# A change to a kernel

A Trainium2 kernel in Tile. Each change is traced through the code before it is run; then its result is given, and at the end why.

## The inputs

From the reference program:

~~~python
D_MODEL = 1024
BATCH = 1
SEQ = 1024
DEPTH = 2
PLE_DIM = 256
EPS = 1e-6
MLA_HEADS = 4
MLA_Q_RANK = 384
MLA_KV_RANK = 256
MLA_NOPE = 128
MLA_ROPE = 64
MLA_V = 128
MLA_WIDTH = MLA_HEADS * MLA_V
ROPE_THETA = 10000.0
Q_BLOCK = 128
GLA_HEADS = 4
GLA_DK = 64
GLA_DV = 128
GLA_WIDTH = GLA_HEADS * GLA_DV
GLA_GATE_RANK = 16
GLA_TAU = 16.0
GLA_CHUNK = 64
D_MIX = MLA_WIDTH + GLA_WIDTH
IN_SPLITS = (
    MLA_Q_RANK,
    MLA_KV_RANK,
    MLA_ROPE,
    MLA_WIDTH,
    GLA_HEADS * GLA_DK,
    GLA_HEADS * GLA_DK,
    GLA_WIDTH,
    GLA_GATE_RANK,
    GLA_GATE_RANK,
    GLA_WIDTH,
)
D_IN = sum(IN_SPLITS)
kernel_name = "hymba_mla_gla_bidir_encoder"
_drawn_inputs = setup_inputs
def setup_inputs(seed: int = 0) -> dict:
    key = jax.random.key(seed)
    ks = jax.random.split(key, 24)
    nrm = lambda k, shape, fan_in: jax.random.normal(k, shape, jnp.float32) * fan_in ** -0.5
    gain = lambda k, shape: 1.0 + 0.02 * jax.random.normal(k, shape, jnp.float32)
    L = DEPTH
    x = jax.random.normal(ks[0], (BATCH, SEQ, D_MODEL), jnp.float32)
    p = jax.random.normal(ks[1], (DEPTH, BATCH, SEQ, PLE_DIM), jnp.float32)
    offs = jax.random.randint(ks[2], (BATCH, 1), 0, 1024, dtype=jnp.int32)
    positions = offs + jnp.arange(SEQ, dtype=jnp.int32)[None, :]
    return {
        "x": x,
        "p": p,
        "positions": positions,
        "ln_mix": gain(ks[3], (L, D_MODEL)),
        "w_in": nrm(ks[4], (L, D_MODEL, D_IN), D_MODEL),
        "mla_q_norm": gain(ks[5], (L, MLA_Q_RANK)),
        "w_uq": nrm(ks[6], (L, MLA_Q_RANK, MLA_HEADS * (MLA_NOPE + MLA_ROPE)), MLA_Q_RANK),
        "mla_kv_norm": gain(ks[7], (L, MLA_KV_RANK)),
        "w_ukv": nrm(ks[8], (L, MLA_KV_RANK, MLA_HEADS * (MLA_NOPE + MLA_V)), MLA_KV_RANK),
        "gla_w_gate_fwd": nrm(ks[9], (L, GLA_GATE_RANK, GLA_HEADS * GLA_DK), GLA_GATE_RANK),
        "gla_b_gate_fwd": 0.1 * jax.random.normal(ks[10], (L, GLA_HEADS * GLA_DK), jnp.float32),
        "gla_w_gate_bwd": nrm(ks[11], (L, GLA_GATE_RANK, GLA_HEADS * GLA_DK), GLA_GATE_RANK),
        "gla_b_gate_bwd": 0.1 * jax.random.normal(ks[12], (L, GLA_HEADS * GLA_DK), jnp.float32),
        "gla_out_norm": gain(ks[13], (L, GLA_DV)),
        "w_out": nrm(ks[14], (L, D_MIX, D_MODEL), D_MIX),
        "ple_norm": gain(ks[15], (L, D_MODEL)),
        "w_ple_gate": nrm(ks[16], (L, D_MODEL, D_MODEL), D_MODEL),
        "w_ple_proj": nrm(ks[17], (L, PLE_DIM, D_MODEL), PLE_DIM),
        "final_norm": gain(ks[18], (D_MODEL,)),
    }
def setup_inputs(seed=0):
    import zlib
    import numpy as np
    out = dict(_drawn_inputs(seed))
    spreads = {}
    factors = {'ln_mix': 2.869,
     'mla_q_norm': 8.0,
     'mla_kv_norm': 8.0,
     'gla_b_gate_fwd': 3.733,
     'gla_b_gate_bwd': 3.884,
     'gla_out_norm': 5.47,
     'ple_norm': 195.749,
     'final_norm': 24.372}
    for name, (base, spread) in spreads.items():
        noise = np.random.default_rng([zlib.crc32(name.encode()), seed]).standard_normal(out[name].shape)
        drawn = base * np.exp(spread * noise) if base else spread * noise
        out[name] = __import__('jax').numpy.asarray(drawn.astype(out[name].dtype))
    for name, factor in factors.items():
        out[name] = (out[name] * factor).astype(out[name].dtype)
    return out
~~~

## The kernel

This version passes the check below. Parts that the changes do not touch are left out, as marked.

~~~python
from contextlib import ExitStack
import numpy as np
import concourse.bass as bass
import concourse.tile as tile
from concourse import mybir
from concourse._compat import with_exitstack
from concourse.masks import make_identity
F32 = mybir.dt.float32
F32R = mybir.dt.float32r
I32 = mybir.dt.int32
U32 = mybir.dt.uint32
AF = mybir.ActivationFunctionType
ALU = mybir.AluOpType
AX = mybir.AxisListType
PSUM = bass.MemoryType.PSUM
P = 128
S = 1024
D = 1024
DEPTH = 2
HC = 512
EPS = 1e-6
NH = 4
CH = 64
NCH = S // CH
TAU = 16.0
SCALE = 192.0 ** -0.5
T_SMALL, T_GQ, T_GK, T_GV, T_CKV, T_CQ, T_GG, T_GA = 0, 1, 3, 5, 9, 11, 14, 18
N_IN = 22
V_LN, V_QN, V_KVN, V_ON, V_PN, V_BG, V_LAYER = 0, 8, 11, 13, 14, 22, 26
V_FIN = DEPTH * V_LAYER
V_INV = V_FIN + 8
NV = V_INV + 1
@with_exitstack
def hybrid_encoder(ctx: ExitStack, tc: tile.TileContext, xT, pT, pos, vecs, w_in, wq, wk, wv,
# ... lines 35 to 37 left out
    cp = ctx.enter_context(tc.tile_pool(name="const", bufs=1))
    wp = ctx.enter_context(tc.tile_pool(name="wp", bufs=2))
    mp = ctx.enter_context(tc.tile_pool(name="mp", bufs=10))
    sp = ctx.enter_context(tc.tile_pool(name="sp", bufs=3))
    pp = ctx.enter_context(tc.tile_pool(name="pp", bufs=2, space=PSUM))
    def dram(shape, name):
        return tc.dram_tile(shape, F32, name=name)
    ident = cp.tile([P, P], F32, name="ident")
    make_identity(nc, ident)
    ones = cp.tile([P, 1], F32, name="ones")
    nc.vector.memset(ones, 1.0)
    ones_r = cp.tile([P, P], F32R, name="ones_r")
    nc.vector.memset(ones_r.bitcast(F32), 1.0)
    mask_f = cp.tile([P, P], F32, name="mask_f")
    mask_b = cp.tile([P, P], F32, name="mask_b")
# ... lines 53 to 58 left out
    vec = cp.tile([P, NV], F32, name="vec")
    nc.sync.dma_start(vec, vecs)
    def bank2(tag="mm"):
        return pp.tile([P, 2, HC], F32, tag=tag, name="ps")
    def flat(t):
        return t.rearrange("p a b -> p (a b)")
    def st(shape=(P, S), dt=F32, name="st"):
        return sp.tile(list(shape), dt, tag="st", name=name)
    def mt(dt=F32, shape=(P, S), name="mt"):
        return mp.tile(list(shape), dt, tag="m", name=name)
    def dump(name, ap):
        if name in dbg:
            nc.sync.dma_start(dbg[name], ap)
    def split(hi, lo, src):
        nc.scalar.activation(hi, src, AF.Copy)
        nc.vector.tensor_tensor(lo, src, hi.bitcast(F32), op=ALU.subtract)
    def split_gain(hi, lo, src, g):
        nc.scalar.activation(hi, src, AF.Copy, scale=g)
        nc.vector.scalar_tensor_tensor(lo, src, g, hi.bitcast(F32), op0=ALU.mult, op1=ALU.subtract)
    def load_split(src, n):
        raw = wp.tile([P, HC], F32, tag="wr", name="wr", bufs=2)
        hi = wp.tile([P, HC], F32R, tag="wh", name="wh", bufs=3)
        lo = wp.tile([P, HC], F32R, tag="wl", name="wl", bufs=3)
        nc.sync.dma_start(raw[:, :n], src)
        split(hi[:, :n], lo[:, :n], raw[:, :n])
        return hi, lo
    def load_w8(src):
        ops = []
        for half in range(2):
            hi, lo = load_split(src[:, half * HC:(half + 1) * HC], HC)
            ops += [(hi[:, k * P:(k + 1) * P], lo[:, k * P:(k + 1) * P]) for k in range(4)]
        return ops
    def mm3(ps, ws, xs):
        n = len(ws)
        for i, ((wh, wl), (xh, xl)) in enumerate(zip(ws, xs)):
            for j, (a, b) in enumerate(((wh, xh), (wl, xh), (wh, xl))):
                for c in range(2):
                    nc.tensor.matmul(ps[:, c, :], lhsT=a, rhs=b[:, c * HC:(c + 1) * HC],
                                     start=(i == 0 and j == 0), stop=(i == n - 1 and j == 2))
    def rstd(acc, width):
        hi, lo = st(dt=F32R, name="sqh"), st(dt=F32R, name="sql")
        split(hi, lo, acc)
        ps = bank2("aux")
        for c in range(2):
            for n, part in enumerate((hi, lo)):
                nc.tensor.matmul(ps[:, c, :], lhsT=ones_r, rhs=part[:, c * HC:(c + 1) * HC],
                                 start=(n == 0), stop=(n == 1))
        r = sp.tile([P, S], F32, tag="rs", name="rs", bufs=2)
        nc.vector.transpose(r, flat(ps))
        a = cp.tile([P, 32], F32, tag="nwa", name="nwa", bufs=2)
        y = cp.tile([P, 32], F32, tag="nwy", name="nwy", bufs=2)
        t = cp.tile([P, 32], F32, tag="nwt", name="nwt", bufs=2)
        nc.vector.tensor_scalar(a, r.rearrange("p (b i) -> p b i", i=32)[:, :, 0], 1.0 / width, EPS,
                                op0=ALU.mult, op1=ALU.add)
        nc.vector.tensor_scalar(y.bitcast(I32), a.bitcast(I32), 1, None, op0=ALU.arith_shift_right)
        nc.vector.tensor_scalar(y.bitcast(I32), y.bitcast(I32), -1.0, float(0x5F3759DF),
                                op0=ALU.mult, op1=ALU.add)
        for _ in range(3):
            nc.vector.tensor_tensor(t, y, y, op=ALU.mult)
            nc.vector.tensor_tensor(t, t, a, op=ALU.mult)
            nc.vector.tensor_scalar(t, t, -0.5, 1.5, op0=ALU.mult, op1=ALU.add)
            nc.vector.tensor_tensor(y, y, t, op=ALU.mult)
        nc.vector.transpose(r, y.unsqueeze(2).to_broadcast((P, 32, 32)))
        return r
    class SquareSum:
        def __init__(self):
            self.acc = None
        def add(self, t):
            if self.acc is None:
                self.acc = sp.tile([P, S], F32, tag="rs", name="acc", bufs=2)
                nc.scalar.activation(self.acc, t, AF.Square)
            else:
                q = st(name="sq")
                nc.scalar.activation(q, t, AF.Square)
                nc.gpsimd.tensor_tensor(self.acc, self.acc, q, op=ALU.add)
    projd = [dram([8, P, S], f"projd{i}") for i in range(DEPTH)]
    h1d = dram([8, P, S], "h1d")
    cosd = dram([P, S], "cosd")
    sind = dram([P, S], "sind")
    def region(name, side):
        cm = tc.tile_pool(name=name, bufs=1, side=side)
        return cm, cm.__enter__()
    LEFT, RIGHT = "left", "right"
    cmX, px = region("x0", LEFT)
    xs = []
    sq = SquareSum()
    for k in range(8):
        raw = st(name="xraw")
        nc.sync.dma_start(raw, xT[k])
        hi = px.tile([P, S], F32R, name=f"x0h{k}")
        lo = px.tile([P, S], F32R, name=f"x0l{k}")
        split_gain(hi, lo, raw, vec[:, V_LN + k:V_LN + k + 1])
        sq.add(raw)
        xs.append((hi, lo))
    cm0, p0 = region("p0", RIGHT)
    posi = p0.tile([P, S], I32, name="posi")
    nc.gpsimd.dma_start(posi, pos.to_broadcast((P, S)))
    ang = p0.tile([P, S], F32, name="ang")
    nc.vector.tensor_copy(ang, posi)
    nc.vector.tensor_scalar(ang, ang, vec[:, V_INV:V_INV + 1], None, op0=ALU.mult)
    MAGIC = 12582912.0
    TWO_PI = 2.0 * np.pi
    C1 = 6.28125
    C2 = float(np.float32(np.round((TWO_PI - C1) * 2 ** 20) / 2 ** 20))
    C3 = float(np.float32(TWO_PI - C1 - C2))
    for dst, quarter in ((sind, 0.0), (cosd, 0.25)):
        kk = p0.tile([P, S], F32, tag="kk", name="kk", bufs=2)
        r = p0.tile([P, S], F32, tag="rr", name="rr", bufs=2)
        nc.vector.tensor_scalar(kk, ang, 1.0 / TWO_PI, quarter, op0=ALU.mult, op1=ALU.add)
        nc.vector.tensor_scalar(kk, kk, MAGIC, None, op0=ALU.add)
        nc.vector.tensor_scalar(kk, kk, -MAGIC, None, op0=ALU.add)
        nc.vector.scalar_tensor_tensor(r, kk, -C1, ang, op0=ALU.mult, op1=ALU.add)
        nc.vector.scalar_tensor_tensor(r, kk, -C2, r, op0=ALU.mult, op1=ALU.add)
        nc.vector.scalar_tensor_tensor(r, kk, -C3, r, op0=ALU.mult, op1=ALU.add)
        if quarter:
            nc.vector.tensor_scalar(r, r, float(np.pi / 2), None, op0=ALU.add)
        nc.vector.tensor_scalar(r, r, 3.1415925, -3.1415925, op0=ALU.min, op1=ALU.max)
        nc.scalar.activation(r, r, AF.Sin)
        nc.sync.dma_start(dst, r)
    for i in range(DEPTH):
        ps_ops = []
        for k in range(2):
            raw = p0.tile([P, S], F32, tag="praw", name="praw", bufs=2)
            nc.sync.dma_start(raw, pT[i, k])
            hi = p0.tile([P, S], F32R, tag="ph", name="ph", bufs=4)
            lo = p0.tile([P, S], F32R, tag="pl", name="pl", bufs=4)
            split(hi, lo, raw)
            ps_ops.append((hi, lo))
        for g in range(4):
            hi, lo = load_split(w_proj[i, g], HC)
            for c in range(2):
                ps = bank2()
                mm3(ps, [(hi[:, (k * 2 + c) * P:(k * 2 + c + 1) * P],
                          lo[:, (k * 2 + c) * P:(k * 2 + c + 1) * P]) for k in range(2)], ps_ops)
                o = st(name="po")
                nc.scalar.activation(o, flat(ps), AF.Copy)
                nc.sync.dma_start(projd[i][g * 2 + c], o)
    cm0.__exit__(None, None, None)
    for L in range(DEPTH):
        vb = L * V_LAYER
        sideA, sideB = (LEFT, RIGHT) if L % 2 == 0 else (RIGHT, LEFT)
        def gv(off, j):
            return vec[:, vb + off + j:vb + off + j + 1]
        gqd, gkd = dram([2 * P, S], f"gqd{L}"), dram([2 * P, S], f"gkd{L}")
        ggd, gad = dram([4, P, S], f"ggd{L}"), dram([4, P, S], f"gad{L}")
        ygd = dram([4, P, S], f"ygd{L}")
        qd = dram([NH, 2, 2, P, HC], f"qd{L}")
        r_x = rstd(sq.acc, D)
        cmG, pg = region(f"g{L}", sideB)
        lr = pg.tile([32, S], F32, name="lr")
        ab = pg.tile([P, S], F32, name="ab")
        nc.gpsimd.memset(ab, 0.0)
        def in_tile(t):
            ps = bank2()
            mm3(ps, load_w8(w_in[L, t]), xs)
            return ps
        def in_small():
            ps = in_tile(T_SMALL)
            nc.vector.tensor_tensor(lr, flat(ps)[0:32], r_x[0:32], op=ALU.mult)
            kr = st(name="kr")
            nc.vector.tensor_tensor(kr[64:128], flat(ps)[64:128], r_x[64:128], op=ALU.mult)
            krd = dram([64, S], f"krd{L}")
            nc.sync.dma_start(krd, kr[64:128])
            return krd
        def in_qk(t, j, dst, scale):
            ps = in_tile(t + j)
            o = st(name="gqk")
            nc.vector.scalar_tensor_tensor(o, flat(ps), scale, r_x, op0=ALU.mult, op1=ALU.mult)
            nc.sync.dma_start(dst[j * P:(j + 1) * P], o)
        def in_v(h):
            ps = in_tile(T_GV + h)
            o = st(name="gvT")
            nc.vector.tensor_tensor(o, flat(ps), r_x, op=ALU.mult)
            pt = bank2("aux")
            fp = flat(pt)
            for b in range(8):
                nc.tensor.transpose(out=fp[:, b * P:(b + 1) * P], in_=o[:, b * P:(b + 1) * P], identity=ident)
            v = pg.tile([P, 8, P], F32, tag="v", name="gv", bufs=2)
            nc.scalar.activation(v.rearrange("p a b -> p (a b)"), fp, AF.Copy)
            return v
        def in_gate(t, j, dst):
            ps = in_tile(t + j)
            o = st(name="gate")
            nc.vector.tensor_tensor(o, flat(ps), r_x, op=ALU.mult)
            nc.scalar.activation(o, o, AF.Silu)
            nc.sync.dma_start(dst[j], o)
        def gla_head(h, v):
            def gt(name):
                return pg.tile([P, S], F32, tag="g", name=name, bufs=6)
            wzt = pg.tile([32, P], F32, tag="wz", name="wzt", bufs=1)
            nc.sync.dma_start(wzt, wz[L, h])
            q2 = pg.tile([P, S], F32, tag="q2", name="q2", bufs=1)
            k2 = pg.tile([P, S], F32, tag="k2", name="k2", bufs=1)
            for t2, src in ((q2, gqd), (k2, gkd)):
                for half in range(2):
                    nc.sync.dma_start(t2[half * CH:(half + 1) * CH], src[h * CH:(h + 1) * CH])
            ps = bank2("aux")
            for c in range(2):
                nc.tensor.matmul(ps[:, c, :], lhsT=wzt, rhs=lr[:, c * HC:(c + 1) * HC], start=True, stop=True)
            z, a = gt("z"), gt("a")
            bg = gv(V_BG, h)
            nc.scalar.activation(z, flat(ps), AF.Identity, bias=bg)
            nc.scalar.activation(a, flat(ps), AF.Abs, bias=bg)
            nc.scalar.activation(a, a, AF.Exp, scale=-1.0)
            nc.scalar.activation(a, a, AF.Ln, bias=1.0)
            nc.vector.scalar_tensor_tensor(z, z, 0.0, a, op0=ALU.min, op1=ALU.subtract)
            b = gt("b")
            nc.vector.tensor_tensor_scan(b[0:CH], rmask[0:CH], z[0:CH], 0.0, op0=ALU.mult, op1=ALU.add)
            nc.vector.tensor_tensor_scan(b[CH:P, ::-1], rmask[CH:P], z[CH:P, ::-1], 0.0, op0=ALU.mult, op1=ALU.add)
            b3 = b.rearrange("p (n c) -> p n c", c=CH)
            ref = pg.tile([P, NCH], F32, tag="ref", name="ref", bufs=2)
            last = pg.tile([P, NCH], F32, tag="last", name="last", bufs=2)
            for rows, ri, li in ((slice(0, CH), CH // 2 - 1, CH - 1), (slice(CH, P), CH // 2, 0)):
                nc.vector.tensor_copy(ref[rows], b3[rows, :, ri])
                nc.vector.tensor_copy(last[rows], b3[rows, :, li])
            d = gt("d")
            nc.vector.tensor_tensor(d.rearrange("p (n c) -> p n c", c=CH), b3,
                                    ref.unsqueeze(2).to_broadcast((P, NCH, CH)), op=ALU.subtract)
            nc.vector.tensor_tensor(ref, last, ref, op=ALU.subtract)
            nc.scalar.activation(ref, ref, AF.Exp, scale=1.0 / TAU)
            nc.scalar.activation(last, last, AF.Exp, scale=1.0 / TAU)
            beta, alpha = ref, last
            qi = gt("qi")
            nc.scalar.activation(qi, d, AF.Exp, scale=1.0 / TAU)
            nc.scalar.activation(d, d, AF.Exp, scale=-1.0 / TAU)
            nc.scalar.activation(b, b, AF.Exp, scale=1.0 / TAU)
            nc.vector.tensor_tensor(d, d, k2, op=ALU.mult)
            nc.vector.tensor_tensor(qi, qi, q2, op=ALU.mult)
            nc.gpsimd.tensor_tensor(b, b, q2, op=ALU.mult)
            ki, qb = d, b
            pt = bank2("aux")
            fp = flat(pt)
            for t in range(8):
                nc.tensor.transpose(out=fp[:, t * P:(t + 1) * P], in_=ki[:, t * P:(t + 1) * P], identity=ident)
            kT = pg.tile([P, 8, P], F32, tag="kT", name="kT")
            nc.scalar.activation(kT.rearrange("p a b -> p (a b)"), fp, AF.Copy)
            at = gt("at")
            nc.gpsimd.memset(at, 0.0)
            blocks = [(at, slice(0, CH), mask_f, flat(bank2("aux"))), (ab, slice(CH, P), mask_b, flat(bank2("aux")))]
            for t in range(8):
                c = slice(t * P, (t + 1) * P)
                for acc, rows, mask, fa in blocks:
                    nc.tensor.matmul(fa[:, c], lhsT=ki[rows, c], rhs=qi[rows, c], start=True, stop=True)
            for acc, rows, mask, fa in blocks:
                nc.vector.copy_predicated(acc.rearrange("p (n c) -> p n c", c=P),
                                          mask.bitcast(U32).unsqueeze(1).to_broadcast((P, 8, P)),
                                          fa.rearrange("p (n c) -> p n c", c=P))
            nc.gpsimd.tensor_tensor(at, at, ab, op=ALU.add)
            sT = pg.tile([P, NCH, P], F32, tag="sT", name="sT")
            nc.gpsimd.memset(sT[0:CH, 0, :], 0.0)
            nc.gpsimd.memset(sT[CH:P, NCH - 1, :], 0.0)
            for half in range(2):
                pu = bank2("aux")
                ups = [pu[:, j % 2, (j // 2) * P:(j // 2 + 1) * P] for j in range(8)]
                for j in range(8):
                    c = half * 8 + j
                    rows = slice((c % 2) * CH, (c % 2) * CH + CH)
                    nc.tensor.matmul(ups[j], lhsT=kT[rows, c // 2, :], rhs=v[rows, c // 2, :],
                                     start=True, stop=True)
                for j in range(8):
                    c = half * 8 + j
                    if c < NCH - 1:
                        nc.scalar.activation(sT[0:CH, c + 1, :], ups[j][0:CH], AF.Copy,
                                             scale=beta[0:CH, c:c + 1])
                    if c > 0:
                        nc.scalar.activation(sT[CH:P, c - 1, :], ups[j][CH:P], AF.Copy,
                                             scale=beta[CH:P, c:c + 1])
            for c in range(1, NCH - 1):
                nc.vector.scalar_tensor_tensor(sT[0:CH, c + 1, :], sT[0:CH, c, :], alpha[0:CH, c:c + 1],
                                               sT[0:CH, c + 1, :], op0=ALU.mult, op1=ALU.add)
                e = NCH - 1 - c
                nc.vector.scalar_tensor_tensor(sT[CH:P, e - 1, :], sT[CH:P, e, :], alpha[CH:P, e:e + 1],
                                               sT[CH:P, e - 1, :], op0=ALU.mult, op1=ALU.add)
            po = bank2("aux")
            fo = flat(po)
            for t in range(8):
                c = slice(t * P, (t + 1) * P)
                nc.tensor.matmul(fo[:, c], lhsT=v[:, t, :], rhs=at[:, c], start=True, stop=False)
                for j in range(2):
                    n = 2 * t + j
                    cc = slice(n * CH, (n + 1) * CH)
                    nc.tensor.matmul(fo[:, cc], lhsT=sT[:, n, :], rhs=qb[:, cc], start=False, stop=(j == 1))
            o = gt("o")
            nc.scalar.activation(o, fo, AF.Copy)
            s2 = SquareSum()
            s2.add(o)
            r = rstd(s2.acc, P)
            nc.vector.scalar_tensor_tensor(o, o, gv(V_ON, 0), r, op0=ALU.mult, op1=ALU.mult)
            gg = st(name="gg")
            nc.sync.dma_start(gg, ggd[h])
            nc.vector.tensor_tensor(o, o, gg, op=ALU.mult)
            nc.sync.dma_start(ygd[h], o)
        rmask = pg.tile([P, S], mybir.dt.bfloat16, name="rmask")
        nc.gpsimd.memset(rmask, 1.0)
        nc.gpsimd.memset(rmask.rearrange("p (n c) -> p n c", c=CH)[:, :, 0:1], 0.0)
        krd = in_small()
        for j in range(4):
            in_gate(T_GG, j, ggd)
        for j in range(2):
            in_qk(T_GQ, j, gqd, 64.0 ** -0.5)
            in_qk(T_GK, j, gkd, 1.0)
            for h in (2 * j, 2 * j + 1):
                gla_head(h, in_v(h))
        def latent(t0, n, off, width):
            raws = []
            s2 = SquareSum()
            for j in range(n):
                ps = in_tile(t0 + j)
                o = st(name="craw") if j == n - 1 else mt(name="craw")
                nc.vector.tensor_tensor(o, flat(ps), r_x, op=ALU.mult)
                s2.add(o)
                raws.append(o)
            r = rstd(s2.acc, width)
            res = []
            for j in range(n):
                nc.vector.scalar_tensor_tensor(raws[j], raws[j], gv(off, j), r, op0=ALU.mult, op1=ALU.mult)
                hi, lo = mt(F32R, name="ch"), mt(F32R, name="cl")
                split(hi, lo, raws[j])
                res.append((hi, lo))
            return res
        ckv = latent(T_CKV, 2, V_KVN, 256)
        cq = latent(T_CQ, 3, V_QN, 384)
# ... lines 381 to 384 left out
        def sl(dt=F32, shape=(P, S), name="s"):
            return p1.tile(list(shape), dt, tag="s", name=name, bufs=8)
# ... lines 387 to 395 left out
        qs = [p1.tile([P, S], F32R, tag="qs", name=f"qs{h}", bufs=4) for h in range(NH)]
# ... lines 397 to 418 left out
        def qtile(name):
            return p2.tile([P, HC], F32R, tag=name, name=name, bufs=3)
# ... lines 421 to 434 left out
        ym = [p1.tile([P, S], F32, tag="ym", name=f"ym{h}", bufs=4) for h in range(NH)]
        def make_k(h):
            hi, lo = load_split(wk[L, h], 2 * P)
            ps = bank2()
            mm3(ps, [(hi[:, k * P:(k + 1) * P], lo[:, k * P:(k + 1) * P]) for k in range(2)], ckv)
            kh = p2.tile([P, S], F32R, tag="kh", name="kh", bufs=2)
            kll = p2.tile([P, S], F32R, tag="kl", name="kll", bufs=2)
            split(kh, kll, flat(ps))
            return kh, kll
        def make_v(pair):
            hi, lo = load_split(wv[L, pair], 4 * P)
            vs = []
            for j in range(2):
                vs.append((p2.tile([P, 8, P], F32R, tag="vh", name="vh", bufs=2),
                           p2.tile([P, 8, P], F32R, tag="vl", name="vl", bufs=2)))
            for half in range(2):
# ... lines 451 to 461 left out
                for j in range(2):
                    src = ps[:, :, j * P:(j + 1) * P]
                    ts = slice(half * 4, half * 4 + 4)
                    split(vs[j][0][:, ts, :], vs[j][1][:, ts, :], src)
            return vs
        def unit(h, c, kk, vv):
            kh, kll = kk
            vh, vl = vv
            cs = slice(c * HC, (c + 1) * HC)
            qh, ql = qtile("qh"), qtile("ql")
            for part, t in ((0, qh), (1, ql)):
                nc.sync.dma_start(t.bitcast(F32), qd[h, c, part])
            ss = []
            for pc in range(4):
                ps = bank2("aux")
                for j in range(2):
                    kt = slice((2 * pc + j) * P, (2 * pc + j + 1) * P)
                    ops = ((kh[:, kt], qh), (kll[:, kt], qh), (kh[:, kt], ql),
                           (ks[:, kt], qs[h][:, cs]), (kl[0:64, kt], qs[h][0:64, cs]))
                    for n, (a, b) in enumerate(ops):
                        nc.tensor.matmul(ps[:, j, :], lhsT=a, rhs=b, start=(n == 0), stop=(n == len(ops) - 1))
                s = sl(name="sc")
                nc.scalar.activation(s, flat(ps), AF.Copy)
                ss.append(s)
            m = mt(name="mx")
            nc.vector.tensor_tensor(m, ss[0], ss[1], op=ALU.max)
            nc.vector.tensor_tensor(m, m, ss[2], op=ALU.max)
            nc.vector.tensor_tensor(m, m, ss[3], op=ALU.max)
            nc.vector.tensor_tensor(m[:, :HC], m[:, :HC], m[:, HC:], op=ALU.max)
            nc.vector.transpose(m[:, HC:], m[:, :HC])
            rq = p2.tile([P, 16], F32, tag="rq", name="rq", bufs=2)
            nc.vector.tensor_reduce(rq, m[:, HC:].rearrange("p (b i) -> p b i", i=32), axis=AX.X, op=ALU.max)
            r4 = p2.tile([32, 4, 16], F32, tag="r4", name="r4", bufs=2)
            for a in range(4):
                nc.vector.tensor_copy(r4[:, a, :], rq[a * 32:(a + 1) * 32])
            nc.vector.tensor_reduce(rq[0:32], r4.rearrange("p a b -> p b a"), axis=AX.X, op=ALU.max)
            for a in range(1, 4):
                nc.vector.tensor_copy(rq[a * 32:(a + 1) * 32], rq[0:32])
            nc.vector.transpose(m[:, :HC], rq.unsqueeze(2).to_broadcast((P, 16, 32)))
            mb = m[:, :HC].unsqueeze(1).to_broadcast((P, 2, HC))
            po = bank2()
            acc = None
            for pc in range(4):
                s = ss[pc]
                s3 = s.rearrange("p (a b) -> p a b", b=HC)
                eng = nc.gpsimd if pc == 3 else nc.vector
                eng.tensor_tensor(s3, s3, mb, op=ALU.subtract)
                nc.scalar.activation(s, s, AF.Exp, scale=SCALE)
                ph = p2.tile([P, 2, HC], F32R, tag="ph", name="ph", bufs=2)
                pl = p2.tile([P, 2, HC], F32R, tag="pl", name="pl", bufs=2)
                nc.scalar.activation(flat(ph), s, AF.Copy)
                nc.vector.tensor_tensor(flat(pl), s, flat(ph).bitcast(F32), op=ALU.subtract)
                if acc is None:
                    acc = mt(name="rsum")
                    nc.gpsimd.tensor_tensor(acc[:, :HC], s[:, :HC], s[:, HC:], op=ALU.add)
                else:
                    nc.gpsimd.tensor_tensor(acc[:, :HC], acc[:, :HC], s[:, :HC], op=ALU.add)
                    nc.gpsimd.tensor_tensor(acc[:, :HC], acc[:, :HC], s[:, HC:], op=ALU.add)
                for j in range(2):
                    kt = 2 * pc + j
                    for n, (a, b) in enumerate(((vh, ph), (vl, ph), (vh, pl))):
                        nc.tensor.matmul(po[:, 0, :], lhsT=a[:, kt, :], rhs=b[:, j, :],
                                         start=(kt == 0 and n == 0), stop=(kt == 7 and n == 2))
            for j in range(4):
                nc.tensor.matmul(po[:, 1, j:j + 1], lhsT=acc[:, j * P:(j + 1) * P], rhs=ones, start=True, stop=True)
            inv = p2.tile([P, 4], F32, tag="inv", name="inv", bufs=2)
            nc.vector.reciprocal(inv, po[:, 1, 0:4])
            for j in range(4):
                nc.tensor.transpose(out=po[:, 1, j * P:(j + 1) * P], in_=inv[:, j:j + 1].to_broadcast((P, P)),
                                    identity=ident)
            g = p2.tile([P, HC], F32, tag="ga", name="ga", bufs=2)
            nc.sync.dma_start(g, gad[h, :, cs])
            rl = acc[:, HC:]
            nc.scalar.activation(rl, po[:, 1, :], AF.Copy)
# ... lines 536 to 544 left out
        cmY, py = region(f"y{L}", sideB)
        ys = [None] * 8
        for j in range(4):
            raw = st(name="yraw")
            nc.sync.dma_start(raw, ygd[j])
            hi, lo = py.tile([P, S], F32R, name=f"yh{4 + j}"), py.tile([P, S], F32R, name=f"yl{4 + j}")
            split(hi, lo, raw)
            ys[4 + j] = (hi, lo)
        for j in range(4):
            hi, lo = py.tile([P, S], F32R, name=f"yh{j}"), py.tile([P, S], F32R, name=f"yl{j}")
# ... lines 555 to 561 left out
        for t in range(8):
# ... lines 563 to 569 left out
            hi, lo = ph_.tile([P, S], F32R, name=f"hh{t}"), ph_.tile([P, S], F32R, name=f"hl{t}")
# ... lines 571 to 581 left out
        for t in range(8):
# ... lines 583 to 592 left out
            if not last_layer:
                nc.sync.dma_start(h1d[t], hs[t])
                hi, lo = px.tile([P, S], F32R, name=f"xh{t}"), px.tile([P, S], F32R, name=f"xl{t}")
# ... lines 596 to 604 left out
def lay_out(x, p, positions, ln_mix, w_in, mla_q_norm, w_uq, mla_kv_norm, w_ukv, gla_w_gate_fwd,
            gla_b_gate_fwd, gla_w_gate_bwd, gla_b_gate_bwd, gla_out_norm, w_out, ple_norm,
            w_ple_gate, w_ple_proj, final_norm):
    A = lambda a: np.asarray(a)
# ... lines 609 to 612 left out
    pT = np.ascontiguousarray(p[:, 0].transpose(0, 2, 1)).reshape(DEPTH, 2, P, S)
    pos = A(positions).reshape(1, S).astype(np.int32)
    def tiles(w, n):
        k, c = w.shape[0] // P, w.shape[1] // n
        return w.reshape(k, P, n, c).transpose(2, 1, 0, 3).reshape(n, P, k * c)
# ... lines 618 to 658 left out
    vecs[:, V_INV] = np.tile(inv, 4)
    return dict(xT=xT, pT=pT, pos=pos, vecs=vecs, w_in=w_in_t, wq=wq_t, wk=wk_t, wv=wv_t, wz=wz,
                w_out=wo_t, w_gate=wg_t, w_proj=wp_t)
def kernel(**inputs):
# ... lines 663 to 666 left out
    args = {k[3:]: nc.dram_tensor(k, v.shape, mybir.dt.from_np(v.dtype), kind="ExternalInput").ap()
            for k, v in arrays.items()}
    out = nc.dram_tensor("out_0", (8, P, S), F32, kind="ExternalOutput").ap()
# ... lines 670 to 675 left out
~~~

## The check

Each version is built for the chip and then run in the instruction-level simulator with its race detector on. The run must end, and the outputs must be finite and agree with the reference within bounds. A version can fail by a data race, a semaphore race, a deadlock, NaN or inf, wrong values, a read of memory that it has not written, or a refusal by the build. The simulator fills memory that was never written with NaN and refuses most reads of bytes that still belong to an earlier tile. Tile gives a tile its slot at its first write; tiles of one tag take their slots in the order in which the code first writes them, while other ready work may be reordered; a deadlock over slots is found when the kernel is built.

## Change 1, to the kernel above

~~~diff
--- before.py
+++ after.py
@@ -95,20 +95,23 @@
                 for c in range(2):
                     nc.tensor.matmul(ps[:, c, :], lhsT=a, rhs=b[:, c * HC:(c + 1) * HC],
                                      start=(i == 0 and j == 0), stop=(i == n - 1 and j == 2))
-    def rstd(acc, width):
-        hi, lo = st(dt=F32R, name="sqh"), st(dt=F32R, name="sql")
-        split(hi, lo, acc)
-        ps = bank2("aux")
-        for c in range(2):
-            for n, part in enumerate((hi, lo)):
-                nc.tensor.matmul(ps[:, c, :], lhsT=ones_r, rhs=part[:, c * HC:(c + 1) * HC],
-                                 start=(n == 0), stop=(n == 1))
-        r = sp.tile([P, S], F32, tag="rs", name="rs", bufs=2)
-        nc.vector.transpose(r, flat(ps))
-        a = cp.tile([P, 32], F32, tag="nwa", name="nwa", bufs=2)
-        y = cp.tile([P, 32], F32, tag="nwy", name="nwy", bufs=2)
-        t = cp.tile([P, 32], F32, tag="nwt", name="nwt", bufs=2)
-        nc.vector.tensor_scalar(a, r.rearrange("p (b i) -> p b i", i=32)[:, :, 0], 1.0 / width, EPS,
+    def rs(dt=F32, name="rs"):
+        return sp.tile([P, S], dt, tag="rs", name=name, bufs=2)
+    def rstd(acc, width, n=S, tmp=st, res=rs):
+        hi, lo = tmp(dt=F32R, name="sqh"), tmp(dt=F32R, name="sql")
+        split(hi[:, :n], lo[:, :n], acc)
+        ps = flat(bank2("aux"))
+        for c in range(0, n, HC):
+            w = slice(c, min(c + HC, n))
+            for i, part in enumerate((hi, lo)):
+                nc.tensor.matmul(ps[:, w], lhsT=ones_r, rhs=part[:, w], start=(i == 0), stop=(i == 1))
+        r = res(name="rstd")
+        nb = n // 32
+        nc.vector.transpose(r[:, :n], ps[:, :n])
+        a = cp.tile([P, 32], F32, tag="nwa", name="nwa", bufs=2)[:, :nb]
+        y = cp.tile([P, 32], F32, tag="nwy", name="nwy", bufs=2)[:, :nb]
+        t = cp.tile([P, 32], F32, tag="nwt", name="nwt", bufs=2)[:, :nb]
+        nc.vector.tensor_scalar(a, r[:, :n].rearrange("p (b i) -> p b i", i=32)[:, :, 0], 1.0 / width, EPS,
                                 op0=ALU.mult, op1=ALU.add)
         nc.vector.tensor_scalar(y.bitcast(I32), a.bitcast(I32), 1, None, op0=ALU.arith_shift_right)
         nc.vector.tensor_scalar(y.bitcast(I32), y.bitcast(I32), -1.0, float(0x5F3759DF),
@@ -118,14 +121,14 @@
             nc.vector.tensor_tensor(t, t, a, op=ALU.mult)
             nc.vector.tensor_scalar(t, t, -0.5, 1.5, op0=ALU.mult, op1=ALU.add)
             nc.vector.tensor_tensor(y, y, t, op=ALU.mult)
-        nc.vector.transpose(r, y.unsqueeze(2).to_broadcast((P, 32, 32)))
+        nc.vector.transpose(r[:, :n], y.unsqueeze(2).to_broadcast((P, nb, 32)))
         return r
     class SquareSum:
         def __init__(self):
             self.acc = None
         def add(self, t):
             if self.acc is None:
-                self.acc = sp.tile([P, S], F32, tag="rs", name="acc", bufs=2)
+                self.acc = rs(name="acc")
                 nc.scalar.activation(self.acc, t, AF.Square)
             else:
                 q = st(name="sq")
@@ -139,6 +142,48 @@
         cm = tc.tile_pool(name=name, bufs=1, side=side)
         return cm, cm.__enter__()
     LEFT, RIGHT = "left", "right"
+    def ple_projection(i):
+        ops = []
+        for k in range(2):
+            raw = st(name="praw")
+            nc.sync.dma_start(raw, pT[i, k])
+            hi, lo = mt(F32R, name="ph"), mt(F32R, name="pl")
+            split(hi, lo, raw)
+            ops.append((hi, lo))
+        for g in range(4):
+            hi, lo = load_split(w_proj[i, g], HC)
+            for c in range(2):
+                ps = bank2()
+                mm3(ps, [(hi[:, (k * 2 + c) * P:(k * 2 + c + 1) * P],
+                          lo[:, (k * 2 + c) * P:(k * 2 + c + 1) * P]) for k in range(2)], ops)
+                o = st(name="po")
+                nc.scalar.activation(o, flat(ps), AF.Copy)
+                nc.sync.dma_start(projd[i][g * 2 + c], o)
+    def rotary_tables():
+        posi = mt(I32, name="posi")
+        nc.gpsimd.dma_start(posi, pos.to_broadcast((P, S)))
+        ang = mt(name="ang")
+        nc.vector.tensor_copy(ang, posi)
+        nc.vector.tensor_scalar(ang, ang, vec[:, V_INV:V_INV + 1], None, op0=ALU.mult)
+        MAGIC = 12582912.0
+        TWO_PI = 2.0 * np.pi
+        C1 = 6.28125
+        C2 = float(np.float32(np.round((TWO_PI - C1) * 2 ** 20) / 2 ** 20))
+        C3 = float(np.float32(TWO_PI - C1 - C2))
+        for dst, quarter in ((sind, 0.0), (cosd, 0.25)):
+            kk, r = mt(name="kk"), mt(name="rr")
+            nc.vector.tensor_scalar(kk, ang, 1.0 / TWO_PI, quarter, op0=ALU.mult, op1=ALU.add)
+            nc.vector.tensor_scalar(kk, kk, MAGIC, None, op0=ALU.add)
+            nc.vector.tensor_scalar(kk, kk, -MAGIC, None, op0=ALU.add)
+            nc.vector.scalar_tensor_tensor(r, kk, -C1, ang, op0=ALU.mult, op1=ALU.add)
+            nc.vector.scalar_tensor_tensor(r, kk, -C2, r, op0=ALU.mult, op1=ALU.add)
+            nc.vector.scalar_tensor_tensor(r, kk, -C3, r, op0=ALU.mult, op1=ALU.add)
+            if quarter:
+                nc.vector.tensor_scalar(r, r, float(np.pi / 2), None, op0=ALU.add)
+            nc.vector.tensor_scalar(r, r, 3.1415925, -3.1415925, op0=ALU.min, op1=ALU.max)
+            nc.scalar.activation(r, r, AF.Sin)
+            nc.sync.dma_start(dst, r)
+    ple_projection(0)
     cmX, px = region("x0", LEFT)
     xs = []
     sq = SquareSum()
@@ -150,50 +195,6 @@
         split_gain(hi, lo, raw, vec[:, V_LN + k:V_LN + k + 1])
         sq.add(raw)
         xs.append((hi, lo))
-    cm0, p0 = region("p0", RIGHT)
-    posi = p0.tile([P, S], I32, name="posi")
-    nc.gpsimd.dma_start(posi, pos.to_broadcast((P, S)))
-    ang = p0.tile([P, S], F32, name="ang")
-    nc.vector.tensor_copy(ang, posi)
-    nc.vector.tensor_scalar(ang, ang, vec[:, V_INV:V_INV + 1], None, op0=ALU.mult)
-    MAGIC = 12582912.0
-    TWO_PI = 2.0 * np.pi
-    C1 = 6.28125
-    C2 = float(np.float32(np.round((TWO_PI - C1) * 2 ** 20) / 2 ** 20))
-    C3 = float(np.float32(TWO_PI - C1 - C2))
-    for dst, quarter in ((sind, 0.0), (cosd, 0.25)):
-        kk = p0.tile([P, S], F32, tag="kk", name="kk", bufs=2)
-        r = p0.tile([P, S], F32, tag="rr", name="rr", bufs=2)
-        nc.vector.tensor_scalar(kk, ang, 1.0 / TWO_PI, quarter, op0=ALU.mult, op1=ALU.add)
-        nc.vector.tensor_scalar(kk, kk, MAGIC, None, op0=ALU.add)
-        nc.vector.tensor_scalar(kk, kk, -MAGIC, None, op0=ALU.add)
-        nc.vector.scalar_tensor_tensor(r, kk, -C1, ang, op0=ALU.mult, op1=ALU.add)
-        nc.vector.scalar_tensor_tensor(r, kk, -C2, r, op0=ALU.mult, op1=ALU.add)
-        nc.vector.scalar_tensor_tensor(r, kk, -C3, r, op0=ALU.mult, op1=ALU.add)
-        if quarter:
-            nc.vector.tensor_scalar(r, r, float(np.pi / 2), None, op0=ALU.add)
-        nc.vector.tensor_scalar(r, r, 3.1415925, -3.1415925, op0=ALU.min, op1=ALU.max)
-        nc.scalar.activation(r, r, AF.Sin)
-        nc.sync.dma_start(dst, r)
-    for i in range(DEPTH):
-        ps_ops = []
-        for k in range(2):
-            raw = p0.tile([P, S], F32, tag="praw", name="praw", bufs=2)
-            nc.sync.dma_start(raw, pT[i, k])
-            hi = p0.tile([P, S], F32R, tag="ph", name="ph", bufs=4)
-            lo = p0.tile([P, S], F32R, tag="pl", name="pl", bufs=4)
-            split(hi, lo, raw)
-            ps_ops.append((hi, lo))
-        for g in range(4):
-            hi, lo = load_split(w_proj[i, g], HC)
-            for c in range(2):
-                ps = bank2()
-                mm3(ps, [(hi[:, (k * 2 + c) * P:(k * 2 + c + 1) * P],
-                          lo[:, (k * 2 + c) * P:(k * 2 + c + 1) * P]) for k in range(2)], ps_ops)
-                o = st(name="po")
-                nc.scalar.activation(o, flat(ps), AF.Copy)
-                nc.sync.dma_start(projd[i][g * 2 + c], o)
-    cm0.__exit__(None, None, None)
     for L in range(DEPTH):
         vb = L * V_LAYER
         sideA, sideB = (LEFT, RIGHT) if L % 2 == 0 else (RIGHT, LEFT)
@@ -204,6 +205,8 @@
         ygd = dram([4, P, S], f"ygd{L}")
         qd = dram([NH, 2, 2, P, HC], f"qd{L}")
         r_x = rstd(sq.acc, D)
+        if L > 0:
+            ple_projection(L)
         cmG, pg = region(f"g{L}", sideB)
         lr = pg.tile([32, S], F32, name="lr")
         ab = pg.tile([P, S], F32, name="ab")
@@ -243,8 +246,8 @@
             nc.scalar.activation(o, o, AF.Silu)
             nc.sync.dma_start(dst[j], o)
         def gla_head(h, v):
-            def gt(name):
-                return pg.tile([P, S], F32, tag="g", name=name, bufs=6)
+            def gt(name, dt=F32):
+                return pg.tile([P, S], dt, tag="g", name=name, bufs=6)
             wzt = pg.tile([32, P], F32, tag="wz", name="wzt", bufs=1)
             nc.sync.dma_start(wzt, wz[L, h])
             q2 = pg.tile([P, S], F32, tag="q2", name="q2", bufs=1)
@@ -286,10 +289,12 @@
             nc.vector.tensor_tensor(qi, qi, q2, op=ALU.mult)
             nc.gpsimd.tensor_tensor(b, b, q2, op=ALU.mult)
             ki, qb = d, b
+            nc.gpsimd.tensor_tensor(k2.rearrange("p (n c) -> p n c", c=CH), ki.rearrange("p (n c) -> p n c", c=CH),
+                                    beta.unsqueeze(2).to_broadcast((P, NCH, CH)), op=ALU.mult)
             pt = bank2("aux")
             fp = flat(pt)
             for t in range(8):
-                nc.tensor.transpose(out=fp[:, t * P:(t + 1) * P], in_=ki[:, t * P:(t + 1) * P], identity=ident)
+                nc.tensor.transpose(out=fp[:, t * P:(t + 1) * P], in_=k2[:, t * P:(t + 1) * P], identity=ident)
             kT = pg.tile([P, 8, P], F32, tag="kT", name="kT")
             nc.scalar.activation(kT.rearrange("p a b -> p (a b)"), fp, AF.Copy)
             at = gt("at")
@@ -309,20 +314,22 @@
             nc.gpsimd.memset(sT[CH:P, NCH - 1, :], 0.0)
             for half in range(2):
                 pu = bank2("aux")
-                ups = [pu[:, j % 2, (j // 2) * P:(j // 2 + 1) * P] for j in range(8)]
                 for j in range(8):
                     c = half * 8 + j
                     rows = slice((c % 2) * CH, (c % 2) * CH + CH)
-                    nc.tensor.matmul(ups[j], lhsT=kT[rows, c // 2, :], rhs=v[rows, c // 2, :],
-                                     start=True, stop=True)
-                for j in range(8):
-                    c = half * 8 + j
-                    if c < NCH - 1:
-                        nc.scalar.activation(sT[0:CH, c + 1, :], ups[j][0:CH], AF.Copy,
-                                             scale=beta[0:CH, c:c + 1])
-                    if c > 0:
-                        nc.scalar.activation(sT[CH:P, c - 1, :], ups[j][CH:P], AF.Copy,
-                                             scale=beta[CH:P, c:c + 1])
+                    nc.tensor.matmul(pu[:, j % 2, (j // 2) * P:(j // 2 + 1) * P], lhsT=kT[rows, c // 2, :],
+                                     rhs=v[rows, c // 2, :], start=True, stop=True)
+                u4 = pu.rearrange("p b (n c) -> p n b c", c=P)
+                if half == 0:
+                    nc.scalar.activation(sT[0:CH, 1:9, :].rearrange("p (n b) c -> p n b c", b=2), u4[0:CH], AF.Copy)
+                    nc.scalar.activation(sT[CH:P, 0, :], u4[CH:P, 0, 1, :], AF.Copy)
+                    nc.scalar.activation(sT[CH:P, 1:7, :].rearrange("p (n b) c -> p n b c", b=2),
+                                         u4[CH:P, 1:4], AF.Copy)
+                else:
+                    nc.scalar.activation(sT[CH:P, 7:15, :].rearrange("p (n b) c -> p n b c", b=2), u4[CH:P], AF.Copy)
+                    nc.scalar.activation(sT[0:CH, 9:15, :].rearrange("p (n b) c -> p n b c", b=2),
+                                         u4[0:CH, 0:3], AF.Copy)
+                    nc.scalar.activation(sT[0:CH, 15, :], u4[0:CH, 3, 0, :], AF.Copy)
             for c in range(1, NCH - 1):
                 nc.vector.scalar_tensor_tensor(sT[0:CH, c + 1, :], sT[0:CH, c, :], alpha[0:CH, c:c + 1],
                                                sT[0:CH, c + 1, :], op0=ALU.mult, op1=ALU.add)
@@ -338,27 +345,27 @@
                     n = 2 * t + j
                     cc = slice(n * CH, (n + 1) * CH)
                     nc.tensor.matmul(fo[:, cc], lhsT=sT[:, n, :], rhs=qb[:, cc], start=False, stop=(j == 1))
-            o = gt("o")
+            o, o2 = gt("o"), gt("o2")
             nc.scalar.activation(o, fo, AF.Copy)
-            s2 = SquareSum()
-            s2.add(o)
-            r = rstd(s2.acc, P)
+            nc.scalar.activation(o2, fo, AF.Square)
+            r = rstd(o2, P, tmp=gt, res=gt)
             nc.vector.scalar_tensor_tensor(o, o, gv(V_ON, 0), r, op0=ALU.mult, op1=ALU.mult)
-            gg = st(name="gg")
+            gg = gt("gg")
             nc.sync.dma_start(gg, ggd[h])
-            nc.vector.tensor_tensor(o, o, gg, op=ALU.mult)
+            nc.gpsimd.tensor_tensor(o, o, gg, op=ALU.mult)
             nc.sync.dma_start(ygd[h], o)
         rmask = pg.tile([P, S], mybir.dt.bfloat16, name="rmask")
         nc.gpsimd.memset(rmask, 1.0)
         nc.gpsimd.memset(rmask.rearrange("p (n c) -> p n c", c=CH)[:, :, 0:1], 0.0)
         krd = in_small()
-        for j in range(4):
-            in_gate(T_GG, j, ggd)
+        if L == 0:
+            rotary_tables()
         for j in range(2):
             in_qk(T_GQ, j, gqd, 64.0 ** -0.5)
             in_qk(T_GK, j, gkd, 1.0)
             for h in (2 * j, 2 * j + 1):
                 gla_head(h, in_v(h))
+                in_gate(T_GG, h, ggd)
         def latent(t0, n, off, width):
             raws = []
             s2 = SquareSum()
@@ -480,7 +487,7 @@
                            (ks[:, kt], qs[h][:, cs]), (kl[0:64, kt], qs[h][0:64, cs]))
                     for n, (a, b) in enumerate(ops):
                         nc.tensor.matmul(ps[:, j, :], lhsT=a, rhs=b, start=(n == 0), stop=(n == len(ops) - 1))
-                s = sl(name="sc")
+                s = st(name="sc") if pc == 3 else sl(name="sc")
                 nc.scalar.activation(s, flat(ps), AF.Copy)
                 ss.append(s)
             m = mt(name="mx")
@@ -500,19 +507,19 @@
             nc.vector.transpose(m[:, :HC], rq.unsqueeze(2).to_broadcast((P, 16, 32)))
             mb = m[:, :HC].unsqueeze(1).to_broadcast((P, 2, HC))
             po = bank2()
-            acc = None
+            for pc in (3, 0, 1, 2):
+                s3 = ss[pc].rearrange("p (a b) -> p a b", b=HC)
+                eng = nc.gpsimd if pc == 3 else nc.vector
+                eng.tensor_tensor(s3, s3, mb, op=ALU.subtract)
+            acc = mt(name="rsum")
             for pc in range(4):
                 s = ss[pc]
-                s3 = s.rearrange("p (a b) -> p a b", b=HC)
-                eng = nc.gpsimd if pc == 3 else nc.vector
-                eng.tensor_tensor(s3, s3, mb, op=ALU.subtract)
                 nc.scalar.activation(s, s, AF.Exp, scale=SCALE)
                 ph = p2.tile([P, 2, HC], F32R, tag="ph", name="ph", bufs=2)
                 pl = p2.tile([P, 2, HC], F32R, tag="pl", name="pl", bufs=2)
                 nc.scalar.activation(flat(ph), s, AF.Copy)
                 nc.vector.tensor_tensor(flat(pl), s, flat(ph).bitcast(F32), op=ALU.subtract)
-                if acc is None:
-                    acc = mt(name="rsum")
+                if pc == 0:
                     nc.gpsimd.tensor_tensor(acc[:, :HC], s[:, :HC], s[:, HC:], op=ALU.add)
                 else:
                     nc.gpsimd.tensor_tensor(acc[:, :HC], acc[:, :HC], s[:, :HC], op=ALU.add)
~~~

### Trace

1. The hunks in diff order.
   - `rs` and `rstd(acc, width, n, tmp, res)`: tags "st", "rs", "aux", "nwa/nwy/nwt", with slices `[:, :n]` and `nb = n // 32`.
   - `SquareSum.add`: `rs(name="acc")`.
   - `ple_projection` and `rotary_tables`: the old region "p0" moves to tags "st" and "m". `ple_projection(0)` runs before region x0, `ple_projection(1)` after `r_x` of layer 1.
   - `gt` takes `dt`.
   - New GpSimd product into `k2`; the transposes read `k2`.
   - `sT` is filled by six multi-chunk copies from `u4`.
   - Tail of `gla_head`: `o2`, `rstd(..., tmp=gt, res=gt)`, `gg = gt("gg")`, product on GpSimd.
   - Call order: `rotary_tables()` after `in_small`; `in_gate(T_GG, h, ggd)` now follows `gla_head(h, in_v(h))`.
   - `unit`: fourth score tile from "st"; subtractions hoisted; `acc` allocated before the loop.

2. `rstd` at n = 1024: c = 0 and 512, with w = 0:512 and 512:1024, one 2 KiB bank each. Per bank, hi has start, then lo has stop. `nb` = 32, so the `a`, `y`, `t` slices cover the whole tile and `(P, nb, 32)` is 1024 columns. The calls that go through `tmp` or `res` match: `gt(dt=F32R, name="sqh")` and `gt(name="rstd")` fit `def gt(name, dt=F32)`; the defaults fit `st` and `rs`. The arithmetic is the earlier one.

3. Do the moved tables still precede their readers? `projd[0]` is written before anything else and `projd[1]` at the start of layer 1, each under the same DRAM name. `sind` and `cosd` are written in layer 0 after `in_small`, before the attention region whose table reads fall in left-out lines. Tag "m" has 10 slots: `ple_projection(0)` uses 4 and the rotary part 6 (posi, ang, two kk, two rr). All are dropped once their readers finish, before `latent` takes its own. `posi` is requested as `mt(I32, ...)`, the same 4 bytes per element. `vec` is loaded by its DMA well ahead. Whether left-out lines keep an "m" tile into layer 1 cannot be told from the printed code.

4. `k2` product: `k2` is last read by `nc.vector.tensor_tensor(d, d, k2, ...)`, so the GpSimd write is a tracked write-after-read. All operands are in SBUF; GpSimd cannot touch PSUM, as the Trainium skill's PSUM page says, and none is asked of it. `beta` is `ref` after its Exp, [128, 16], broadcast over 64 columns: column n*64+i gets beta[:, n]. Previously the scale was applied to row dk of chunk c's product; scaling the feature row of the key before the contraction over time gives the same product. The block matmuls still take unscaled `ki`. The numbers agree.

5. `sT` copies: `u4[p, n, b, :]` is chunk 2n+b.
   - Half 0, forward: chunks 0..7 go to 1..8 (`1:9`). Backward: chunk 1 goes to 0, chunks 2..7 to `1:7`.
   - Half 1, backward: chunks 8..15 go to `7:15`. Forward: 8..13 go to `9:15`, and chunk 14 = `u4[3, 0]` goes to 15.
   
   With the memsets of slot 0 forward and 15 backward, all 16 slots are written in both halves. Sources have three free dims. A ScalarE read over two banks is allowed, since the Trainium skill's advanced-details page says that one instruction may read multiple PSUM banks. The matmuls keep bank j%2 with row tile j%2, so differing row tiles stay in differing banks.

6. Slots of tag "g" (6): z, a, b, d, qi, at, then o, o2, sqh, sql, rstd, gg. When `o` is written, z and a are finished; d and qi end with the block matmuls and `at` and b with the `fo` matmuls, all of which precede `o`. Six tail tiles fit in six slots, and the next head's z waits only for tail tiles whose readers are already issued. No cycle is found.

7. Who writes `ggd[h]` before `nc.sync.dma_start(gg, ggd[h])`? The only printed writer is `nc.sync.dma_start(dst[j], o)` in `in_gate`, with `dst = ggd`. In the earlier version `for j in range(4): in_gate(T_GG, j, ggd)` ran before every head. That loop is gone; the new order is `gla_head(h, in_v(h))` followed by `in_gate(T_GG, h, ggd)`.
   - h = 0, L = 0: `gla_head` traces the load of `ggd[0]`. `ggd` comes from `dram([4, P, S], f"ggd{L}")` and no instruction has written any byte of it. The write of `ggd[0]` is traced next.
   - h = 1: only `ggd[0]` is written, yet `ggd[1]` is read.
   - h = 3: slices 0..2 are written, yet `ggd[3]` is read.
   - L = 1 has a new tensor `ggd1` and repeats it.

8. Could reordering save the read? Dependencies follow the traced order: the read comes first, so the later store of `ggd[h]` is a write-after-read that must wait for it. The right values cannot arrive on any schedule. They would not come from an earlier layer either, because `dram` is called anew in each layer and makes a new tensor. The bytes are never written at the time of the load; the simulator has NaN in them. Were the load let through, `nc.gpsimd.tensor_tensor(o, o, gg, op=ALU.mult)` would spread it into `ygd` and the output.

9. `unit`: ss[3] from "st" (3 slots) lives from its copy to the last sum of its unit; the other three are in tag "s". Each of the four tiles has `mb` subtracted once, then Exp in order 0..3; pc = 0 writes `acc[:, :HC]` first and the rest add to it. `rl = acc[:, HC:]` is written later by the Copy. Values are as before; lines after it are left out.

10. Weighing: the rewritten `rstd`, the `sT` copies and the softmax order hold on the printed lines. The gate load before its store is certain in every head and on every schedule. The first symptom should be a load from DRAM that was never written; NaN downstream would be its consequence were the load let through, and a refusal by the builder of a read of a tile not yet written is the less likely form.

Verdict before the run: it reads memory that it has not written, or goes out of bounds (chance of passing: 3 in 100).

### Result

The version produced NaN or inf.

~~~text
NonfiniteError: ggd0_338 has 131072 nan elements, 100%
~~~

## Trying a fix

Steps 7 and 8 found this fault. The message's ggd0_338 is layer 0's `ggd`, and 131072 is 128 * 1024, one whole slice `ggd[h]`, all NaN. The repair must trace `in_gate(T_GG, h, ggd)` before the same head's `gla_head`.

~~~diff
--- before.py
+++ after.py
@@ -365,6 +365,6 @@
             in_qk(T_GK, j, gkd, 1.0)
             for h in (2 * j, 2 * j + 1):
+                in_gate(T_GG, h, ggd)
                 gla_head(h, in_v(h))
-                in_gate(T_GG, h, ggd)
         def latent(t0, n, off, width):
             raws = []
~~~

Each `ggd[h]` is now stored before its load is traced, so the load becomes a tracked read after write in both layers, and the gates stay spread over the heads. No tile is added. The order of first writes changes in tags "st", "mm", "wr", "wh" and "wl", but `in_gate` is finished by its own store and holds nothing for the head. The remaining risk is a fault in the attention part that the NaN hid, with some of its lines left out. Chance of passing: 90 in 100.

The patched version passed the check.

The pass confirms that storing `ggd[h]` before the head's load cures the fault. The feared hidden attention fault did not show. The patched version was not run on a chip. The gates stay spread over the heads; what is given up is the change's placing of each gate projection after its head. Loading `gg` and multiplying only once `in_gate` has been called would keep that placing, so "must" in the try is too strict.

## Why change 1 failed

A load is ordered only behind stores traced before it, and a store traced later waits for that load as a write-after-read. Change 1 traced the load of each `ggd[h]`, inside `gla_head`, before the only printed store of that slice, so the load met the simulator's NaN fill. Before the change, `for j in range(4): in_gate(T_GG, j, ggd)` ran ahead of all heads, and that protected the load.

A chip would be harmed too: the gate factor would be whatever that DRAM held, not the Silu output.

The trace in hindsight. Step 7 decided it, with step 8 excluding a rescue by reordering. The unwritten load showed as NaN in the loaded DRAM tensor.

Two counts are false. Step 1, "six multi-chunk copies": there are six copies, but four cover several chunks; those into `sT[CH:P, 0, :]` and `sT[0:CH, 15, :]` cover one each. Step 5, "Sources have three free dims": four do; `u4[CH:P, 0, 1, :]` and `u4[0:CH, 3, 0, :]` have one. Step 5's "chunk 2n+b" holds as written for half 0 only; in half 1 it is chunk 8+2n+b, which is what the step's own list uses.

Step 10's doubt about a builder refusal is settled: the build went through. Steps 3 and 9 rested partly on left-out lines. The patched version shares the rewritten `rstd`, `sT` copies and softmax order, so they pass the check as part of it.

To carry over. When a call that fills a DRAM scratch tensor is moved, or the load of that tensor is, check that the store of each part is still traced before every load that needs it, including a load hidden inside a helper such as `gla_head`.
